# A change to a kernel

A Trainium2 kernel in raw Bass. Each change is traced through the code before it is run; then its result is given, and at the end why.

## The inputs

From the reference program:

~~~python
D_MODEL = 1024
BATCH = 1
SEQ = 512
DEPTH = 1
HEAD_DIM = 64
HEADS_PER_GROUP = 4
DILATION_GROUPS = ((128, 1), (512, 4), (2048, 16))
N_GROUPS = len(DILATION_GROUPS)
N_ATTN_HEADS = N_GROUPS * HEADS_PER_GROUP
ATTN_WIDTH = N_ATTN_HEADS * HEAD_DIM
ATTN_OUT_WIDTH = HEADS_PER_GROUP * HEAD_DIM
QUERY_BLOCK = 128
CONV_WIDTH = D_MODEL // 2
CONV_KERNEL = 31
N_BRANCHES = 2
SPLIT_POINTS = (ATTN_WIDTH, 2 * ATTN_WIDTH, 3 * ATTN_WIDTH, 3 * ATTN_WIDTH + 2 * CONV_WIDTH)
IN_COLS = 3 * ATTN_WIDTH + 2 * CONV_WIDTH + N_BRANCHES * D_MODEL
N_BUCKETS = 32
MAX_DISTANCE = 2048
N_EXPERTS = 16
N_EXPERT_GROUPS = 4
EXPERTS_PER_GROUP = N_EXPERTS // N_EXPERT_GROUPS
TOP_K = 2
D_FF_EXPERT = D_MODEL
MOE_BLOCK = 128
ALPHA = (2 * DEPTH) ** 0.25
BETA = (8 * DEPTH) ** -0.25
LN_EPS = 1e-5
kernel_name = "hybrid_dilated_attn_conformer_grouped_moe_deepnorm"
_drawn_inputs = setup_inputs
def setup_inputs(seed: int = 0) -> dict:
    key = jax.random.key(seed)
    ks = jax.random.split(key, 18)
    f32 = jnp.float32
    def nrm(k, shape, fan_in, scale=1.0):
        return jax.random.normal(k, shape, f32) * (scale * fan_in ** -0.5)
    def gain(k, shape):
        return 1.0 + 0.02 * jax.random.normal(k, shape, f32)
    def small(k, shape):
        return 0.02 * jax.random.normal(k, shape, f32)
    x = jax.random.normal(ks[0], (BATCH, SEQ, D_MODEL), f32)
    w_in = nrm(ks[1], (DEPTH, D_MODEL, IN_COLS), D_MODEL)
    w_in = w_in.at[..., 2 * ATTN_WIDTH:3 * ATTN_WIDTH].multiply(BETA)
    return {
        "x": x,
        "w_in": w_in,
        "w_attn_out": nrm(ks[2], (DEPTH, ATTN_OUT_WIDTH, D_MODEL), ATTN_OUT_WIDTH),
        "w_conv_out": nrm(ks[3], (DEPTH, CONV_WIDTH, D_MODEL), CONV_WIDTH),
        "w_o": nrm(ks[4], (DEPTH, D_MODEL, D_MODEL), D_MODEL, BETA),
        "conv_w": nrm(ks[5], (DEPTH, CONV_KERNEL, CONV_WIDTH), CONV_KERNEL),
        "conv_b": small(ks[6], (DEPTH, CONV_WIDTH)),
        "conv_ln_g": gain(ks[7], (DEPTH, CONV_WIDTH)),
        "conv_ln_b": small(ks[8], (DEPTH, CONV_WIDTH)),
        "ln_mix_g": gain(ks[9], (DEPTH, D_MODEL)),
        "ln_mix_b": small(ks[10], (DEPTH, D_MODEL)),
        "expert_w_gate_up": nrm(ks[11], (DEPTH, N_EXPERTS, D_MODEL, 2 * D_FF_EXPERT), D_MODEL, BETA),
        "expert_w_down": nrm(ks[12], (DEPTH, N_EXPERTS, D_FF_EXPERT, D_MODEL), D_FF_EXPERT, BETA),
        "ln_ffn_g": gain(ks[13], (DEPTH, D_MODEL)),
        "ln_ffn_b": small(ks[14], (DEPTH, D_MODEL)),
        "router_w": nrm(ks[15], (D_MODEL, N_EXPERTS), D_MODEL),
        "rel_bias": 0.5 * jax.random.normal(ks[16], (N_BUCKETS, N_ATTN_HEADS), f32),
    }
def setup_inputs(seed=0):
    import zlib
    import numpy as np
    out = dict(_drawn_inputs(seed))
    spreads = {}
    factors = {'conv_b': 6.404,
     'conv_ln_g': 25.363,
     'conv_ln_b': 64.631,
     'ln_ffn_g': 20.876,
     'ln_ffn_b': 21.752,
     'rel_bias': 20.761,
     'ln_mix_b': 2.702,
     'w_attn_out': 3.86}
    for name, (base, spread) in spreads.items():
        noise = np.random.default_rng([zlib.crc32(name.encode()), seed]).standard_normal(out[name].shape)
        drawn = base * np.exp(spread * noise) if base else spread * noise
        out[name] = __import__('jax').numpy.asarray(drawn.astype(out[name].dtype))
    for name, factor in factors.items():
        out[name] = (out[name] * factor).astype(out[name].dtype)
    return out
~~~

## The kernel

This version passes the check below. Parts that the changes do not touch are left out, as marked.

~~~python
from contextlib import ExitStack
import math
import numpy as np
import concourse.bass as bass
from concourse import mybir
F32 = mybir.dt.float32
F32R = mybir.dt.float32r
I32 = mybir.dt.int32
ALU = mybir.AluOpType
ACT = mybir.ActivationFunctionType
AX = mybir.AxisListType
P = 128
D = 1024
S = 512
NT = S // P
KT = D // P
# ... lines 17 to 20 left out
GW = HPG * HD
AW = NG * GW
CW = D // 2
# ... lines 24 to 27 left out
NE = 16
EG = 4
FF = D
# ... lines 31 to 34 left out
CH = 2048
CC = CH // KT
RM, HM = 3, 2
RE = 16
# ... lines 39 to 41 left out
GU, DN = 8, 4
TAB = 32
MAXOV = TAB - 1 - NE
HALF = P // 2
STRIP = 32
# ... lines 47 to 55 left out
STEPS = [(i, half) for i in range(FIXED) for half in ((None,) if SHARE[i] <= 3 else (0, 1))]
# ... lines 57 to 61 left out
def ring_slot(p):
    return None if p in EARLY else (p - sum(q < p for q in EARLY)) % RE
def freed_by(p):
    return max(q for q in range(p) if ring_slot(q) == ring_slot(p))
# ... lines 66 to 68 left out
    i, half = STEPS[j]
# ... lines 70 to 76 left out
def chunk_places():
    gate, down, at = [], [], 0
    for j, (i, half) in enumerate(STEPS):
# ... lines 80 to 87 left out
GATE_AT, DOWN_AT, STATIC = chunk_places()
LATER_AT = GATE_AT[2] + GU
SPLIT = {GATE_AT[j] + c for j, (_, half) in enumerate(STEPS) if half is not None for c in range(gates(half))}
LATE = STATIC - 12 * FIXED
LATE_SLOTS = [ring_slot(STATIC - RE + k) for k in range(12)]
REST_SLOTS = [ring_slot(STATIC - DN + k) for k in range(DN)]
PRESUM = 2
LATE_BANK = 5
def mixer_chunks():
    q0, k0, v0, u0, g0 = 0, AW, 2 * AW, 3 * AW, 3 * AW + 2 * CW
    out = []
    for half in range(2):
# ... lines 100 to 103 left out
    out += [("in", g0 + D + c * CC) for c in range(4)]
# ... lines 105 to 109 left out
NM = len(CHUNKS)
# ... lines 111 to 120 left out
STEP_UNIT = {s: u for u, s in enumerate(UNIT_STEP)}
# ... lines 122 to 148 left out
def build(nc, x, w_attn_out, w_conv_out, w_o, ln_mix_g, ln_mix_b, expert_w_gate_up, expert_w_down,
# ... lines 150 to 152 left out
    with ctx:
# ... lines 154 to 166 left out
        x1 = at("x1", [P, NT, D], F32, 88)
# ... lines 168 to 183 left out
        lnm = at("lnm", [P, D], F32, 112)
        csil = at("csil", [P, 2, S], F32, 128)
        RAW_KB = (184.5, 160, 168.5, 176.5, 152, 40, 48, 32, 0, 16, 56, 72, 64, 80, 8, 24)
        raw_e = [at(f"raw_e{s}", [P, CH], F32, RAW_KB[s]) for s in range(RE)]
        raw_0 = at("raw_0", [P, CH], F32, 112)
        raw_1 = [at(f"raw_1{k}", [P, D], F32, (120, 148)[k]) for k in range(2)]
        gate_0 = at("gate_0", [P, CH], F32, 137)
        gate_1 = [at(f"gate_1{k}", [P, D], F32, (104, 124)[k]) for k in range(2)]
        xe = [at(f"xe{s}", [P, D], F32, (104, 108)[s]) for s in range(2)]
        xe2 = at("xe2", [HALF, D], F32, 112)
        ye2 = at("ye2", [HALF, D], F32, 112)
        ye = [at(f"ye{s}", [P, D], F32, (116, 120)[s]) for s in range(2)]
# ... lines 196 to 206 left out
        x1T = [at("x1T0", [P, D], F32, 128), at("x1T1", [P, D], F32, 132)]
# ... lines 208 to 212 left out
        yt = [at(f"yt{t}", [P, 2, D], F32, RAW_KB[REST_SLOTS[t]]) for t in range(NT)]
        ot = [at(f"ot{t}", [P, D], F32, 32 + 4 * t) for t in range(NT)]
        lnf = at("lnf", [P, 2, D], F32, RAW_KB[6])
        small = [194.5]
        def tiny(name, shape, dt=F32):
            n = int(np.prod(shape[1:])) * 4
# ... lines 219 to 284 left out
        ps = ctx.enter_context(nc.psum_tensor("ps", [P, 8, S], F32)).ap()
        x1n = nc.dram_tensor("x1n", [S, D], F32).ap()
        yd = nc.dram_tensor("yd", [2 * S, D], F32).ap()
        slotd = nc.dram_tensor("slotd", [P * TAB, 3], I32).ap()
        raw_in_m = [sem(f"raw_in_m{s}") for s in range(RM)]
        SHARED = {5: 1, 6: 2, 7: 0}
        raw_in = [raw_in_m[SHARED[s]] if s in SHARED else sem(f"raw_in{s}") for s in range(RE)]
        M_USES = [len(range(SHARED[s], NM, RM)) if s in SHARED else 0 for s in range(RE)]
# ... lines 293 to 300 left out
        cleared, ahead_in, yd_clear, last_in, last_ready = (
            sem(n) for n in ("cleared", "ahead_in", "yd_clear", "last_in", "last_ready"))
# ... lines 303 to 313 left out
        cT_done, cstat, cnorm, cb_T, c_silu, c_hi, c_ready = (
            sem(n) for n in ("cT_done", "cstat", "cnorm", "cb_T", "c_silu", "c_hi", "c_ready"))
        sig1, sig0 = sem("sig1"), sem("sig0")
        mcv, mga, merged_sum, m_hi, m_ready = (sem(n) for n in ("mcv", "mga", "merged_sum", "m_hi", "m_ready"))
        xr_in, wo_done, wo_used, lnv, x1_ready = (
            sem(n) for n in ("xr_in", "wo_done", "wo_used", "lnv", "x1_ready"))
        z_half, x1_T, x1T_sb, logits, rv, r_exp, sel_ready, rank_mm, tables = (
            sem(n) for n in ("z_half", "x1_T", "x1T_sb", "logits", "rv", "r_exp", "sel_ready", "rank_mm", "tables"))
        newton, residual = sem("newton"), sem("residual")
        lg_strips, lg_sb = sem("lg_strips"), sem("lg_sb")
        ln1_scaled, ln1_gain = sem("ln1_scaled"), sem("ln1_gain")
        rwv, rw_sum, nmr_ready = sem("rwv"), sem("rw_sum"), sem("nmr_ready")
        row_T, row_sb, x1n_out = (sem(n) for n in ("row_T", "row_sb", "x1n_out"))
        diag_ready, sum_ready, fin_last, presum = (
            sem(n) for n in ("diag_ready", "sum_ready", "fin_last", "presum"))
        pool_set, lnf_in = sem("pool_set"), sem("lnf_in")
        idv, sel_blk, idx_mm = (sem(n) for n in ("idv", "sel_blk", "idx_mm"))
        xe_in = [sem(f"xe_in{s}") for s in range(2)]
        xe_late, second, xe_T, xt_ready = (sem(n) for n in ("xe_late", "second", "xe_T", "xt_ready"))
        silu_done, he_ready, he_T, hT_ready = (sem(n) for n in ("silu_done", "he_ready", "he_T", "hT_ready"))
        yc_ready, ye_ready, y_late, ye_free = (sem(n) for n in ("yc_ready", "ye_ready", "y_late", "ye_free"))
        y_out = [sem(f"y_out{s}") for s in range(2)]
        slots_in, pidx = sem("slots_in"), sem("pidx")
        steps_begun = sem("steps_begun")
        fin_s, fv, fin_ready, lgv, crstd, lrstd, frstd, csd, lsd, fsd = (
            sem(n) for n in ("fin_s", "fv", "fin_ready", "lgv", "crstd", "lrstd", "frstd", "csd", "lsd", "fsd"))
        out_st = sem("out_st")
        wco_v = w_conv_out.rearrange("a (k p) c -> p (a k) c", p=P)
# ... lines 342 to 348 stand in the diff
        x1n_v = x1n.rearrange("(t p) d -> t p d", p=P)
        yd_v = yd.rearrange("(t p k) d -> t p k d", p=P, k=2)
        def mixer_source(n):
            kind, c = CHUNKS[n]
            if kind in ("in", "vpair"):
                return w_in_chunks[n].rearrange("p (k c) -> p k c", k=KT if kind == "in" else 4)
            if kind == "conv":
                return wco_v[:, :, c * 512:(c + 1) * 512]
            if kind == "attn":
                return wao_v
            return wo_v[:, 2 * c:2 * c + 2, :]
        def in_tiles(tile, n):
            kind, _ = CHUNKS[n]
            k = {"in": KT, "vpair": 4, "conv": CT, "attn": 2, "o": 2}[kind]
            return tile.rearrange("p (k c) -> p k c", k=k)
        def rows_of(i):
            n = slots_of(i)
            flat = xt_strip[i % 2] if isinstance(i, int) else xt_strip[1]
            return flat[:, 0:KT * n].rearrange("p (k c) -> p k c", c=n)
        def wide_rows(i, g, o):
            tile = ye[i % 2] if g < 4 else ye2
            return tile[g % 4 * STRIP:(g % 4 + 1) * STRIP, o * 256:(o + 1) * 256]
        def by_row(units):
            return units.rearrange("r n (c p k) -> r (n c) k p", c=2, k=2)
        def by_tile(units):
            return units.rearrange("r n (c k p) -> r (n c) k p", c=2, k=2)
        SUM_BANK = (6, 4, 0, 2)
        def last_piece(g, o):
            first = o // 2 * HALF + g * STRIP
            dst = ye_last[first:first + STRIP, o % 2 * 256:(o % 2 + 1) * 256]
            src = ps[o * STRIP:(o + 1) * STRIP, LATE_BANK, g * 256:(g + 1) * 256]
# ... lines 380 to 401 stand in the diff
            def load(p, src):
                sp.wait_ge(chunk_used, freed_by(p) + 1)
                if p in SPLIT:
                    fetch_half(ring_slot(p), src)
                else:
                    fetch(ring_slot(p), src)
            def load_late(p, slot, src):
                sp.wait_ge(chunk_used, p - 11)
                fetch(slot, src)
            early = [wgu_v[0, c] for c in range(GU)] + [wgu_v[1, c] for c in range(GU)]
            early += [wdn_v[0, c] for c in range(DN - LATER)]
            def fetch_ring(slot):
                fetch(slot, early[[p for p in range(RE + AHEAD - LATER) if ring_slot(p) == slot][0]])
            first = in_tiles(raw_m[0], 0)
            for p, (k0, k1) in enumerate(PIECES):
                sp.dma_start(xr[:, k0:k1], x_columns[k0:k1].rearrange("k p s -> p k s")).then_inc(x_in[p], 16)
                sp.dma_start(first[:, k0:k1], mixer_source(0)[:, k0:k1]
                             ).then_inc(front_in[p] if p < len(front_in) else raw_in_m[0], 16)
            for n in range(1, NM):
                if n >= RM:
                    sp.wait_ge(lo_ready, n - RM + 1)
                if n == 2:
                    sp.dma_start(ident, c_square[0]).then_inc(sq_in, 16)
                if n == 12:
                    fetch_ring(0)
                if n == 23:
                    sp.wait_ge(cb_T, CT)
# ... lines 429 to 438 left out
            for k in range(2):
                sp.dma_start(gate_1[k], early[EARLY[0]][:, k * D:(k + 1) * D]).then_inc(gate_in[0], 16)
            sp.dma_start(raw_0, wdn_v[0, DN - LATER]).then_inc(ahead_in, 16)
            for k in range(2):
                sp.dma_start(raw_1[k], wdn_v[0, DN - 1, :, k * D:(k + 1) * D]).then_inc(ahead_in, 16)
            for slot in (5, 6, 7):
                sp.wait_ge(lo_ready, NM - 7 + slot)
                fetch_ring(slot)
            sp.wait_ge(wo_used, 2)
            for slot in (8, 9):
                fetch_ring(slot)
            sp.wait_ge(wo_used, 3)
            for slot in (10, 11):
                fetch_ring(slot)
            sp.wait_ge(wo_done, NT + 1)
            for slot in range(12, RE):
                fetch_ring(slot)
# ... lines 456 to 467 left out
            nblk = sp.value_load(eti[0:1, TAB:TAB + 1], min_val=0, max_val=MAXOV) + NE
            with sp.Fori(FIXED, nblk) as i:
                cur = sp.value_load(eti[0:1, bass.ds(i, 1)], min_val=0, max_val=NE - 1)
                prev = sp.value_load(eti[0:1, bass.ds(i - 1, 1)], min_val=0, max_val=NE - 1)
# ... lines 472 to 475 left out
            final = sp.value_load(eti[0:1, bass.ds(nblk - 1, 1)], min_val=0, max_val=NE - 1)
            def read_back(t):
                sp.dma_start(yt[t], yd_v[t]).then_inc(token_in[t], 16)
            for c in range(DN - 1):
                load_late(nblk * 12 + LATE + c, LATE_SLOTS[c], down_source(final, c))
            sp.wait_ge(y_out[0], FIXED // 2 * 16)
            sp.wait_ge(y_out[1], FIXED // 2 * 16)
            sp.wait_ge(y_late, (nblk - FIXED) * 16)
            sp.wait_ge(second, 32)
            read_back(0)
            load_late(nblk * 12 + LATE + DN - 1, LATE_SLOTS[DN - 1], down_source(final, DN - 1))
            read_back(1)
            sp.wait_ge(chunk_used, nblk * 12 + LATE)
            for j, v in enumerate((ln_ffn_g, ln_ffn_b)):
                sp.dma_start(lnf[:, j], bass.AP(v.tensor, 0, [[0, P], [1, D]])).then_inc(lnf_in, 16)
            for t in range(PRESUM, NT):
# ... lines 492 to 500 left out
        def _(pool):
# ... lines 502 to 523 left out
            def fetch_rows(dst, index, table, done):
                pool.indirect_dma_start(dst, None, table, bass.IndirectOffsetOnAxis(index, 0),
                                        bounds_check=S - 1, oob_is_err=False).then_inc(done, 16)
            def store_rows(index, src, done):
                pool.indirect_dma_start(yd, bass.IndirectOffsetOnAxis(index, 0), src, None,
# ... lines 529 to 537 left out
            def scatter(i):
                n = min(slots_of(i), P)
                pool.wait_ge(ye_ready, i + 1)
# ... lines 541 to 543 left out
                elif i == WIDE + 1:
                    pool.wait_ge(second, 32)
                    pool.dma_start(lnm, bass.AP(ln_mix_g.tensor, 0, [[0, P], [1, D]])).then_inc(ln_in, 16)
                elif i == WIDE + 3:
                    pool.wait_ge(ln1_gain, NT)
                    pool.dma_start(lnm, bass.AP(ln_mix_b.tensor, 0, [[0, P], [1, D]])).then_inc(ln_in, 16)
# ... lines 550 to 562 left out
            nblk = pool.value_load(eti[0:1, TAB:TAB + 1], min_val=0, max_val=MAXOV) + NE
            pool.wait_ge(y_out[0], FIXED // 2 * 16)
            pool.sem_inc(ye_free, 1)
            def store_last(i, copies):
                pool.tensor_copy(sidx[0:HALF], slots[0:HALF, bass.ds(3 * i + 1, 1)]).then_inc(pidx, 1)
                pool.wait_ge(ye_ready, i + 1)
# ... lines 569 to 575 left out
            for side in range(2):
                pool.dma_start(last_slots[side * HALF:(side + 1) * HALF],
                               slotd.rearrange("(s i) c -> i s c", s=P)[bass.ds(nblk - 1, 1), 0:HALF]
                               .rearrange("a s c -> (a s) c")).then_inc(last_in, 16)
            with pool.Fori(FIXED, nblk) as i:
                pool.wait_ge(xe_T, i)
                pool.sem_inc(steps_begun, 1)
                pool.tensor_copy(gidx[0:HALF], slots[0:HALF, bass.ds(3 * i + 3, 1)]).then_inc(pidx, 1)
# ... lines 584 to 593 left out
        def _(pe):
            def with_hi(dst, a1, b1, a2, b2, first):
                pe.matmul(dst, a1, b1, start=first, stop=False)
                pe.matmul(dst, a2, b2, start=False, stop=False)
            def with_lo(dst, a, b, last):
                return pe.matmul(dst, a, b, start=False, stop=last)
# ... lines 600 to 602 left out
            def first_chunk():
                h_, l_ = in_tiles(hi_m[0], 0), in_tiles(lo_m[0], 0)
                sides = [slice(c * P, (c + 1) * P) for c in range(2)]
                for p, (k0, k1) in enumerate(PIECES):
# ... lines 607 to 609 left out
                    for k in range(k0, k1):
                        for c, cols in enumerate(sides):
                            pe.matmul(ps[:, c], h_[:, k, cols], xh[:, k], start=(k == 0), stop=False)
                    pe.wait_ge(xl_ready, p + 1)
                    for k in range(k0, k1):
                        for c, cols in enumerate(sides):
                            pe.matmul(ps[:, c], h_[:, k, cols], xl[:, k], start=False, stop=False)
                    pe.wait_ge(lo_ready if last else front_lo, 1 if last else p + 1)
                    for k in range(k0, k1):
                        for c, cols in enumerate(sides):
                            mm = pe.matmul(ps[:, c], l_[:, k, cols], xh[:, k], start=False, stop=(k == KT - 1))
# ... lines 621 to 626 left out
                if u >= 1:
                    pe.wait_ge(s_add, u)
                if u == 0:
                    pe.wait_ge(glu_done, CT)
                for a in range(2):
                    for m in range(2):
                        q = qk[a * HD:(a + 1) * HD, g % 2, 0, m]
                        k = qk[a * HD:(a + 1) * HD, g % 2, 1, m]
                        keys = k[:, (i - 1) * P:(i + 1) * P] if w > P else tokens(k, g, i)
                        mm = pe.matmul(ps[:, 2 + a, m * w:(m + 1) * w], tokens(q, g, i), keys, start=True, stop=True)
                mm.then_inc(att_s, 1)
            def transpose_probs(u):
                g, i = divmod(u, NT)
                w = 2 * P if g == 0 and i > 0 else P
                pe.wait_ge(att_p, u + 1)
                if u >= 1:
                    pe.wait_ge(pt_evac, u)
                for kt in range(w // P):
                    for a in range(2):
                        for m in range(2):
                            mm = pe.transpose(ps[:, 4 + kt, (2 * a + m) * P:(2 * a + m + 1) * P],
                                              sc[:, u % 2, a, m, kt * P:(kt + 1) * P], ident)
                mm.then_inc(att_t, 1)
            def weighted_values(u):
                g, i = divmod(u, NT)
                tiles = [i - 1, i] if g == 0 and i > 0 else [i]
                pe.wait_ge(pt_evac, u + 1)
# ... lines 654 to 663 stand in the diff
                                           start=(n == 0), stop=(n == len(tiles) - 1))
                mm.then_inc(att_o, 1)
            def values_half(i, part):
                n = PAIR + part
                h_, l_ = in_tiles(hi_m[n % HM], n), in_tiles(lo_m[n % HM], n)
                if i == 0:
                    pe.wait_ge(hi_ready, n + 1)
                for kk in range(4):
                    k = 4 * part + kk
                    with_hi(ps[:, i % 2], tokens(xh[:, k], 1, i), h_[:, kk], tokens(xl[:, k], 1, i), h_[:, kk], k == 0)
                if i == 0:
                    pe.wait_ge(lo_ready, n + 1)
                for kk in range(4):
                    k = 4 * part + kk
                    mm = with_lo(ps[:, i % 2], tokens(xh[:, k], 1, i), l_[:, kk], k == KT - 1)
                return mm
            def values_pair(s):
                i = s - 18
                if i % 2 == 0:
                    pe.wait_ge(proj_evac, s - 9)
                    values_half(i, 0)
                    pe.wait_ge(proj_evac, s - 8)
                    values_half(i + 1, 0).then_inc(pair_used, 1)
                values_half(i, 1).then_inc(proj_done, 1)
            first_chunk()
            pe.wait_ge(sq_in, 16)
            for s in range(2, 58):
# ... lines 691 to 753 left out
                if s in (12, 13):
                    g, half = 0, s - 12
                    for q in range(2):
                        i = 2 * half + q
                        dst = ps[:, bank, q * GW:(q + 1) * GW]
                        for k in range(KT):
                            with_hi(dst, tokens(xh[:, k], g, i), h_[:, k], tokens(xl[:, k], g, i), h_[:, k], k == 0)
                        if first and q == 0:
                            pe.wait_ge(lo_ready, n + 1)
                        for k in range(KT):
                            mm = with_lo(dst, tokens(xh[:, k], g, i), l_[:, k], k == KT - 1)
                elif s < 42:
                    cols = slice((s % 2) * P, (s % 2 + 1) * P)
                    for k in range(KT):
                        with_hi(ps[:, bank], h_[:, k, cols], xh[:, k], h_[:, k, cols], xl[:, k], k == 0)
                    if first:
                        pe.wait_ge(lo_ready, n + 1)
                    for k in range(KT):
                        mm = with_lo(ps[:, bank], l_[:, k, cols], xh[:, k], k == KT - 1)
                elif s < 50:
                    if s == 42:
                        pe.wait_ge(c_ready, CT)
                    cols = slice((s - 42) % 4 * P, ((s - 42) % 4 + 1) * P)
                    for k in range(CT):
                        with_hi(ps[:, bank], h_[:, k, cols], ch[:, k], h_[:, k, cols], cl[:, k], k == 0)
                    if first:
                        pe.wait_ge(lo_ready, n + 1)
                    for k in range(CT):
                        mm = with_lo(ps[:, bank], l_[:, k, cols], ch[:, k], k == CT - 1)
                else:
                    if s == 50:
                        pe.wait_ge(aT_ready, 2)
                    cols = slice((s - 50) * P, (s - 49) * P)
                    for k in range(2):
                        with_hi(ps[:, bank], h_[:, k, cols], aTh[:, k], h_[:, k, cols], aTl[:, k], k == 0)
                    if first:
                        pe.wait_ge(lo_ready, n + 1)
                    for k in range(2):
                        mm = with_lo(ps[:, bank], l_[:, k, cols], aTh[:, k], k == 1)
# ... lines 793 to 819 left out
            for place, (c, t) in enumerate(order):
# ... lines 821 to 885 left out
                                           x1[:, t, half * 512:(half + 1) * 512], start=(t == 0), stop=(t == NT - 1))
                mm.then_inc(row_T, 1)
            def turn_rows(b):
                pe.wait_ge(row_sb, (1, 2, 3, 5)[b])
                pe.transpose(ps[:, 5 + b // 2 * 2, b * P:(b + 1) * P], pick[:, b * P:(b + 1) * P], ident).then_inc(row_T, 1)
            def lookup(t):
                mm = pe.matmul(ps[:, 4, 0:2], pe_sel[:, 1, t], vt[:, t], start=(t == 0), stop=(t == NT - 1))
                if t == NT - 1:
                    mm.then_inc(idx_mm, 1)
            def transpose_rows(i, done):
                n = min(slots_of(i), P)
                if not (isinstance(done, int) and done == 0):
                    pe.wait_ge(hT_ready, done)
                if isinstance(i, int):
                    pe.wait_ge(xe_in[i % 2], (i + 1) // 2 * 16)
                else:
                    pe.wait_ge(xe_late, (i - FIXED + 1) * 16)
                    pe.sem_inc(steps_begun, 1)
                src = xe[i % 2] if isinstance(i, int) else xe[1]
                for k in range(KT):
                    mm = pe.transpose(ps[:, 6 + k // 4, k % 4 * n:(k % 4 + 1) * n], src[0:n, k * P:(k + 1) * P],
                                      ident[0:n, 0:n])
                if isinstance(i, int) and i == WIDE:
                    pe.wait_ge(second, 16)
                    for k in range(KT):
                        mm = pe.transpose(ps[:, 5, k * HALF:(k + 1) * HALF], xe2[:, k * P:(k + 1) * P],
                                          ident[0:HALF, 0:HALF])
# ... lines 913 to 918 stand in the diff
                        mm = pe.matmul(ps[at_, bank + g], xt[:, c, g * STRIP:(g + 1) * STRIP],
                                       cols[s], start=(c == 0), stop=(c == GU - 1))
                mm.then_inc(chunk_used, 1)
            def half_gate_chunk(i, c, w, xt, bank):
                for k in (2 * c, 2 * c + 1):
                    for g in range(strips_of(i)):
                        for s in range(4):
                            at_ = slice(s * STRIP, (s + 1) * STRIP)
                            col = k % 2 * D + s * 256
                            mm = pe.matmul(ps[at_, bank + g // 2, g % 2 * 256:(g % 2 + 1) * 256],
                                           xt[:, k, g * STRIP:(g + 1) * STRIP], w[:, col:col + 256],
                                           start=(k == 0 and g % 2 == 0), stop=(k == KT - 1), skip_group_check=True)
                mm.then_inc(chunk_used, 1)
            def down_chunk(i, c, w, h):
                for g in range(strips_of(i)):
                    for k in range(2):
                        for o in range(2):
                            at_ = slice((2 * k + o) * STRIP, (2 * k + o + 1) * STRIP)
                            kk = 2 * c + k
                            mm = pe.matmul(ps[at_, g], h[:, g, kk % 4, kk // 4],
                                           w[k][:, o * 512:(o + 1) * 512],
                                           start=(c == 0), stop=(c == DN - 1))
                mm.then_inc(chunk_used, 1)
            def last_down_chunk(c, w, h):
                for k in (2 * c, 2 * c + 1):
                    for g in range(SHARE[FIXED]):
                        for s in range(4):
                            at_ = slice(s * STRIP, (s + 1) * STRIP)
                            col = k % 2 * D + s * 256
# ... lines 948 to 951 left out
            def half_down_chunk(i, half, c, w, h):
                for k in (2 * c, 2 * c + 1):
                    for g in range(strips_of(i)):
                        for s in range(4):
                            at_ = slice(s * STRIP, (s + 1) * STRIP)
                            col = k % 2 * D + s * 256
# ... lines 958 to 972 left out
            def first_block():
# ... lines 974 to 979 left out
                for c in range(GU):
# ... lines 981 to 989 left out
                    else:
                        pe.wait_ge(raw_in[ring_slot(c)], landed(c))
                        w = [raw_e[ring_slot(c)]]
# ... lines 993 to 1003 left out
            def gate_up(j, between=None, behind=None):
# ... lines 1005 to 1008 left out
                for c in range(gates(half)):
                    p = GATE_AT[j] + c
                    slot = ring_slot(p)
                    pe.wait_ge(raw_in[slot], landed(p))
                    if half is None:
                        gate_chunk(i, c, [raw_e[slot]], rows_of(i), gate_bank(j))
                    else:
                        half_gate_chunk(i, c, raw_e[slot], rows_of(i), gate_bank(j))
# ... lines 1017 to 1019 left out
                    behind()
                if half != 0 and i + 1 < FIXED:
                    transpose_rows(i + 1, j)
            def first_down():
                pe.wait_ge(hT_ready, 1)
                for c in range(DN - LATER):
                    p = DOWN_AT[0] + c
                    w = raw_e[ring_slot(p)]
                    pe.wait_ge(raw_in[ring_slot(p)], landed(p))
                    down_chunk(0, c, [w[:, 0:D], w[:, D:]], hT[0])
            def rest_of_first_down():
                pe.wait_ge(ahead_in, 48)
                down_chunk(0, DN - LATER, [raw_0[:, 0:D], raw_0[:, D:]], hT[0])
                down_chunk(0, DN - 1, raw_1, hT[0])
            def down(j):
                i, half = STEPS[j]
                pe.wait_ge(hT_ready, j + 1)
                if i > 0 and half != 1:
                    pe.wait_ge(ye_ready, i)
                for c in range(downs(half)):
                    p = DOWN_AT[j] + c
                    slot = ring_slot(p)
                    pe.wait_ge(raw_in[slot], landed(p))
                    parts = [raw_e[slot][:, 0:D], raw_e[slot][:, D:]]
                    if half is None:
                        down_chunk(i, c, parts, hT[j % 2])
                    else:
                        half_down_chunk(i, half, c, raw_e[slot], hT[j % 2])
# ... lines 1048 to 1055 stand in the diff
                for c in range(GU):
                    slot = LATE_SLOTS[DN + c]
                    pe.wait_ge(raw_in[slot], (i - FIXED + USES[slot] + 1) * 16)
                    gate_chunk(i, c, [raw_e[slot]], rows_of(i), gate_bank(i))
            def late_down_chunk(i, c):
                slot = LATE_SLOTS[c]
                pe.wait_ge(raw_in[slot], (i + 1 - FIXED + USES[slot] + 1) * 16)
                last_down_chunk(c, raw_e[slot], hT[0])
            def late_down(i):
                pe.wait_ge(hT_ready, i + EXTRA + 1)
                for c in range(DN):
                    late_down_chunk(i, c)
            first_block()
            gate_up(1, lambda: transpose_hidden(0, 1))
            first_down()
            gate_up(2, lambda: transpose_hidden(1, 2), rest_of_first_down)
            down(1)
            for j in range(3, len(STEPS)):
                gate_up(j)
                down(j - 1)
            pe.wait_ge(tables, 2)
            nblk = pe.value_load(eti[0:1, TAB:TAB + 1], min_val=0, max_val=MAXOV) + NE
            with pe.Fori(FIXED, nblk) as i:
                transpose_hidden(i - 1 + EXTRA, i - 1)
                transpose_rows(i, i + EXTRA)
                late_down(i - 1)
                late_gate_up(i)
                pe.wait_ge(ye_ready, i)
            def add_residual(t, halves=(0, 1)):
                for half in halves:
                    pe.matmul(ps[:, SUM_BANK[t] + half], ident, x1[:, t, half * 512:(half + 1) * 512],
                              start=True, stop=False)
            def add_rows(t, rows, stationary):
                for half in range(2):
                    pe.matmul(ps[:, SUM_BANK[t] + half], stationary, rows[:, half * 512:(half + 1) * 512],
                              start=False, stop=False)
            def add_last(t):
                for half in range(2):
                    at_ = slice(half * HALF, (half + 1) * HALF)
                    pe.matmul(ps[:, SUM_BANK[t] + half], last_pick[at_, t], ye_last[at_], start=False, stop=True
                              ).then_inc(sum_ready, 1)
            pe.wait_ge(residual, NT)
            add_residual(PRESUM)
            transpose_hidden(nblk - 1 + EXTRA, nblk - 1)
            add_residual(NT - 1)
# ... lines 1101 to 1114 stand in the diff
                    add_rows(t, yt[t][:, 1], gate_diag[:, 1, t])
                add_last(t)
        @block.scalar
        def _(act):
            def cut(n):
                act.wait_ge(raw_in_m[n % RM], 16 * (n // RM + 1))
                if n == PAIR + HM:
                    act.wait_ge(pair_used, 2)
                elif HM <= n < 24 + HM:
                    act.wait_ge(proj_done, STEP_END[n - HM] + 1)
                elif n >= HM:
                    act.wait_ge(wo_used, n - HM - 23)
                act.activation(hi_m[n % HM], raw_m[n % RM], ACT.Copy).then_inc(hi_ready, 1)
            def deviation(t, wait, n, done):
                act.wait_ge(wait, n)
                act.activation(sd[:, t], mv[:, t, 1:2], ACT.Sqrt, bias=cst[:, 36:37]).then_inc(done, 1)
            act.wait_ge(pool_set, 1)
            act.activation(warm, ones[:, 0:1], ACT.Copy)
            for p, (k0, k1) in enumerate(PIECES):
                last = p == len(PIECES) - 1
                act.wait_ge(x_in[p], 16)
                act.activation(xh[:, k0:k1], xr[:, k0:k1], ACT.Copy).then_inc(xh_ready, 1)
                act.wait_ge(raw_in_m[0] if last else front_in[p], 16)
                act.activation(hi_m[0][:, k0 * CC:k1 * CC], raw_m[0][:, k0 * CC:k1 * CC], ACT.Copy
                               ).then_inc(hi_ready if last else front_hi, 1)
            def evacuate(s):
                act.wait_ge(proj_done, s + 1)
# ... lines 1142 to 1183 left out
            def outputs_T(u):
                g, i = divmod(u, NT)
                act.wait_ge(att_o, u + 1)
                src = ps[:, 6, 0:2 * P].rearrange("p (m c) -> p m c", m=2)
                act.activation(tokens(oT[:, g], g, i), src, ACT.Copy).then_inc(o_evac, 1)
# ... lines 1189 to 1290 left out
            def rows(i):
                act.wait_ge(xe_T, i)
                n = min(slots_of(i), P)
                dst = rows_of(i)
                for k in range(KT):
                    ins = act.activation(dst[:, k, 0:n], ps[:, 6 + k // 4, k % 4 * n:(k % 4 + 1) * n], ACT.Identity,
                                         scale=gb[:, 0, k:k + 1], bias=gb[:, 1, k:k + 1])
                if isinstance(i, int) and i == WIDE:
                    for k in range(KT):
                        ins = act.activation(dst[:, k, P:P + HALF], ps[:, 5, k * HALF:(k + 1) * HALF], ACT.Identity,
                                             scale=gb[:, 0, k:k + 1], bias=gb[:, 1, k:k + 1])
                ins.then_inc(xt_ready, 1)
            def output(i, used):
                n = strips_of(i)
                act.wait_ge(chunk_used, used)
                if not (isinstance(i, int) and i == 0):
                    act.wait_ge(ye_ready, i)
# ... lines 1308 to 1352 left out
            nblk = act.value_load(eti[0:1, TAB:TAB + 1], min_val=0, max_val=MAXOV) + NE
            with act.Fori(FIXED, nblk) as i:
# ... lines 1355 to 1358 left out
            act.wait_ge(chunk_used, nblk * 12)
            act.wait_ge(y_out[1], FIXED // 2 * 16)
            for g in range(SHARE[FIXED]):
                for o in range(4):
                    dst, src = last_piece(g, o)
                    ins = act.activation(dst, src, ACT.Copy)
            ins.then_inc(ye_ready, 1)
# ... lines 1366 to 1372 left out
        def _(dve):
# ... lines 1374 to 1390 left out
            def conv(ops):
                for j, k in ops:
                    t = conv_at[0]
                    w = cwt[:, j, k:k + 1]
                    src = hg[:, j, k:k + S]
                    if k == 0:
# ... lines 1397 to 1399 left out
                        dve.tensor_scalar(cacc[:, j], src, w, cwt[:, j, TAPS:TAPS + 1], ALU.mult, ALU.add).then_inc(conv_op, 1)
                    else:
                        dve.wait_ge(conv_op, t - 1)
                        dve.scalar_tensor_tensor(cacc[:, j], src, w, cacc[:, j], ALU.mult, ALU.add).then_inc(conv_op, 1)
# ... lines 1404 to 1406 left out
            for p, (k0, k1) in enumerate(PIECES):
# ... lines 1408 to 1414 left out
            def add_bias(u):
# ... lines 1416 to 1422 left out
                dst = sc[:, u % 2, :, :, 0:w]
                bias = bm12[:, g - 1] if g else bm if w > P else bm[:, :, :, P:2 * P]
                src = ps[:, 2:4, 0:2 * w].rearrange("p a (m w) -> p a m w", m=2)
                dve.tensor_tensor(dst, src, bias, ALU.add).then_inc(s_add, 1)
                dve.wait_ge(s_add, u + 1)
                dve.tensor_reduce(nmx[:, u].rearrange("p (a m) -> p a m", a=2), dst, AX.X, ALU.max, negate=True
# ... lines 1429 to 1446 left out
            for s in range(59):
# ... lines 1448 to 1454 left out
                taps = CONV_PLAN.get(s, [])
# ... lines 1456 to 1461 left out
                if s == 22:
                    dve.wait_ge(small_in, 96)
                    rwb = dest.rearrange("p a t e -> p (a t) e")[:, 0:KT]
                    for j, prod in enumerate((rwg, rwb)):
# ... lines 1466 to 1468 left out
                    for j, prod in enumerate((rwg, rwb)):
                        dve.tensor_reduce(rsum[:, j], prod.rearrange("p k e -> p e k"), AX.X, ALU.add).then_inc(rwv, 1)
                if s == 26:
                    dve.wait_ge(rw_sum, 1)
                    dve.tensor_scalar(rsum[:, 0], ps[:, 7, 0:NE], 1.0 / D, None, ALU.mult).then_inc(rwv, 1)
# ... lines 1474 to 1604 left out
            for t in range(NT):
# ... lines 1606 to 1611 left out
                else:
                    scaled_logits(0)
                    token_duels(0, 1)
                    for half in range(2):
                        dve.wait_ge(wo_done, NT + half)
                        cols = x1[:, t, half * 512:(half + 1) * 512]
                        dve.scalar_tensor_tensor(cols, cols, ALPHA, ps[:, 2 * t + half], ALU.mult, ALU.add
# ... lines 1619 to 1623 left out
                        dve.bn_stats(stats[:, t, half], cols).then_inc(lnv, 1)
# ... lines 1625 to 1656 left out
            def gate_weights():
                for k, oh in enumerate((oh1, oh2)):
# ... lines 1659 to 1692 left out
            def slot_addresses():
# ... lines 1694 to 1708 left out
                for k, oh in enumerate((oh1, oh2)):
# ... lines 1710 to 1776 left out
            def hidden(j):
                n = banks_of(j)
                dve.wait_ge(he_T, j + 1)
                dst = hT[j % 2] if isinstance(j, int) else hT[0]
                dve.tensor_copy(dst[:, 0:n].rearrange("p g b h c -> p (g b h c)"), two_banks(6)[:, 0:n * 256]
                                ).then_inc(hT_ready, 1)
            def output(i, used=None):
                n = strips_of(i)
                dst = ye[i % 2] if isinstance(i, int) else ye[0]
# ... lines 1786 to 1799 left out
                elif n <= 3:
                    for g in range(n):
                        for o in range(2):
                            at_ = slice(o * STRIP, (o + 1) * STRIP)
                            ins = dve.tensor_tensor(dst[g * STRIP:(g + 1) * STRIP, o * 512:(o + 1) * 512],
# ... lines 1805 to 1810 left out
                ins.then_inc(ye_ready, 1)
# ... lines 1812 to 1822 left out
            def gate_diagonals():
                dve.wait_ge(x1_ready, NT)
                for k in range(2):
                    for t in range(PRESUM, NT):
# ... lines 1827 to 1854 left out
            nblk = dve.value_load(eti[0:1, TAB:TAB + 1], min_val=0, max_val=MAXOV) + NE
            with dve.Fori(FIXED, nblk) as i:
# ... lines 1857 to 1867 left out
            ins.then_inc(last_ready, 1)
            dve.wait_ge(residual, NT)
            for t in range(PRESUM):
                dve.wait_ge(token_in[t], 16)
                for k in range(2):
                    if k == 1:
                        dve.wait_ge(presum, 2 * t + 1)
                    dve.scalar_tensor_tensor(x1[:, t], yt[t][:, k], gwt[:, k, t:t + 1], x1[:, t], ALU.mult, ALU.add
                                             ).then_inc(presum, 1)
# ... lines 1877 to 1888 left out
def bucket(dist):
# ... lines 1890 to 1892 left out
    v = np.log(np.float32(dist) / np.float32(exact)) / np.float32(math.log(MAXDIST / exact)) * np.float32(NBUCKET - exact)
    return min(exact + int(v), NBUCKET - 1)
def constants():
    sq = np.zeros((5, P, P), np.float32)
    sq[0] = np.eye(P)
    sq[1] = np.triu(np.ones((P, P)), 1)
    sq[2] = np.arange(P)
    sq[3, :, 0:16] = np.arange(16)
    tok = np.arange(NT)[None, :] * P + np.arange(P)[:, None]
    sq[3, :, 16:20] = tok + 1
    for place, at in enumerate(BY_PLACE):
        sq[3, :, 40 + place] = at
        sq[3, :, 96 + place] = slots_of(at)
    sq[3, :, 56:72] = 15 - np.arange(16)
# ... lines 1907 to 1911 left out
    sq[3, :, 88:95] = HALF * np.arange(7)
    sq[3, :, 24:28] = np.arange(4)
    sq[3, :, 36] = EPS
    for s in range(4):
        sq[3, s * STRIP:s * STRIP + NE, 112:128] = np.eye(NE)
# ... lines 1917 to 1920 left out
def bias_places():
    places = np.full((NG, GTW), NBUCKET)
    for g, dil in enumerate(DIL):
# ... lines 1924 to 1934 left out
def bias_rows(rel_bias):
    table = np.concatenate([np.asarray(rel_bias), np.full((1, NG * HPG), NEG, np.float32)])
    places, p = bias_places(), np.arange(P)[:, None]
    near = places[0][P - 1 - p + np.arange(2 * P)]
    tiles = [table[near, a + 2 * m] for a in range(2) for m in range(2)]
    for g in (1, 2):
        far = places[g][2 * P - 1 - p + np.arange(P)]
        tiles += [table[far, g * HPG + a + 2 * m] for a in range(2) for m in range(2)]
    return np.concatenate(tiles, axis=1)
def chunk_rows(w_in):
    by_tile = np.asarray(w_in)[0].reshape(KT, P, -1)
    chunks = []
    for kind, c in CHUNKS:
        if kind == "in":
            part = by_tile[:, :, c:c + CC]
        elif kind == "vpair":
            part = by_tile[4 * c:4 * c + 4, :, 2 * AW + GW:3 * AW]
        else:
            break
        chunks.append(part.transpose(1, 0, 2).reshape(P, CH))
    return np.stack(chunks)
_INS = ["x", "w_attn_out", "w_conv_out", "w_o", "ln_mix_g", "ln_mix_b", "expert_w_gate_up", "expert_w_down",
        "ln_ffn_g", "ln_ffn_b", "router_w"]
def kernel(**inputs):
    import concourse.bacc as bacc
    from concourse.bass_utils import run_bass_kernel_spmd
    nc = bacc.Bacc("TRN2", target_bir_lowering=False, num_devices=1)
    arrays, args = {}, []
    columns = np.stack([np.asarray(inputs[n]).reshape(KT, P).T for n in ("ln_mix_g", "ln_mix_b")], axis=1)
    taps = np.concatenate([np.asarray(inputs[n]).reshape(-1, CW) for n in ("conv_w", "conv_b", "conv_ln_g", "conv_ln_b")])
    laid_out = [("c_square", constants()), ("ln_mix_columns", columns),
                ("x_columns", np.asarray(inputs["x"])[0].T.reshape(KT, P, S)),
# ... lines 1967 to 1973 stand in the diff
    args.append(nc.dram_tensor("out_0", (1, S, D), F32, kind="ExternalOutput").ap())
    build(nc, *args)
    r = run_bass_kernel_spmd(nc, [arrays], core_ids=[0])
    return r.results[0]["out_0"]
~~~

## The check

Each version is built for the chip and then run in the instruction-level simulator with its race detector on. The run must end, and the outputs must be finite and agree with the reference within bounds. A version can fail by a data race, a semaphore race, a deadlock, NaN or inf, wrong values, a read of memory that it has not written, or a refusal by the build. The simulator fills memory that was never written with NaN and refuses most reads of bytes that still belong to an earlier tile.

## Change 1, to the kernel above

~~~diff
--- before.py
+++ after.py
@@ -342,7 +342,7 @@
         wao_v = w_attn_out.rearrange("a (k p) c -> p (a k) c", p=P)
         wo_v = w_o.rearrange("a (k p) c -> p (a k) c", p=P)
         wgu_v = expert_w_gate_up.rearrange("a e (k p) c -> (a e) k p c", p=P)
-        wgh_v = expert_w_gate_up.rearrange("a e (j k p) (t h c) -> (a e) h j p k t c", p=P, k=2, t=2, h=2)
+        wgh_v = expert_w_gate_up.rearrange("a e (j k p) (h c) -> (a e) h j p k c", p=P, k=2, h=2)
         wdn_v = expert_w_down.rearrange("a e (c p k) n -> (a e) c p (k n)", p=P, k=2)
         x_v = x.rearrange("b (t p) d -> p (b t) d", p=P)
         out_v = out.rearrange("b (t p) d -> (b t) p d", p=P)
@@ -380,22 +380,20 @@
             return dst, src
         def landed(p):
             s = ring_slot(p)
-            return 16 * (M_USES[s] + sum(1 + (q in SPLIT) for q in range(p + 1) if ring_slot(q) == s))
+            return 16 * (M_USES[s] + sum(ring_slot(q) == s for q in range(p + 1)))
         block = ctx.enter_context(nc.Block())
         @block.sync
         def _(sp):
             def fetch(slot, src):
                 sp.dma_start(raw_e[slot], src).then_inc(raw_in[slot], 16)
             def fetch_half(slot, src):
-                dst = raw_e[slot].rearrange("p (k t c) -> p k t c", k=2, t=2)
-                for k in range(2):
-                    sp.dma_start(dst[:, k], src[:, k]).then_inc(raw_in[slot], 16)
+                sp.dma_start(raw_e[slot].rearrange("p (k c) -> p k c", k=2), src).then_inc(raw_in[slot], 16)
             def gate_source(e, half, c):
                 if isinstance(e, int):
                     return wgu_v[e, c] if half is None else wgh_v[e, half, c]
                 if half is None:
                     return wgu_v[bass.ds(e, 1)].rearrange("a c p n -> (a c) p n")[c]
-                return wgh_v[bass.ds(e, 1)].rearrange("a h j p k t c -> (a h) j p k t c")[half][c]
+                return wgh_v[bass.ds(e, 1)].rearrange("a h j p k c -> (a h) j p k c")[half][c]
             def down_source(e, c):
                 return wdn_v[e, c] if isinstance(e, int) else wdn_v[bass.ds(e, 1)].rearrange(
                     "a c p n -> (a c) p n")[c]
@@ -654,10 +652,10 @@
                 pe.wait_ge(proj_evac, (6, 14, 14)[g])
                 if u >= 1:
                     pe.wait_ge(o_evac, u)
-                for a in range(2):
-                    for m in range(2):
-                        h = 2 * m + a
-                        for n, kt in enumerate(tiles):
+                for m in range(2):
+                    for n, kt in enumerate(tiles):
+                        for a in range(2):
+                            h = 2 * m + a
                             mm = pe.matmul(ps[a * HD:(a + 1) * HD, 6, m * P:(m + 1) * P],
                                            vv[g][:, kt, h * HD:(h + 1) * HD],
                                            pT[:, n * S + (2 * a + m) * P:n * S + (2 * a + m + 1) * P],
@@ -913,6 +911,7 @@
                 mm.then_inc(xe_T, 1)
             def gate_chunk(i, c, w, xt, bank):
                 cols = [part[:, q * 512:(q + 1) * 512] for part in w for q in range(4 // len(w))]
+                cols = [cols[0], cols[2], cols[1], cols[3]]
                 for g in range(strips_of(i)):
                     for s in range(4):
                         at_ = slice(s * STRIP, (s + 1) * STRIP)
@@ -1048,8 +1047,7 @@
                     if c == downs(half) - 2 and j + 2 < len(STEPS):
                         following, part = STEPS[j + 1]
                         transpose_hidden(j + 1, following if part == 0 else min(following + 1, FIXED - 1))
-            USES = [M_USES[s] + sum(1 + (q in SPLIT) for q in range(STATIC) if ring_slot(q) == s)
-                    for s in range(RE)]
+            USES = [M_USES[s] + sum(ring_slot(q) == s for q in range(STATIC)) for s in range(RE)]
             def late_gate_up(i):
                 pe.wait_ge(xt_ready, i)
                 pe.wait_ge(he_ready, i + EXTRA)
@@ -1101,14 +1099,13 @@
             pe.wait_ge(hT_ready, nblk + EXTRA)
             for c in range(DN):
                 late_down_chunk(nblk - 1, c)
+            for t in range(PRESUM):
+                pe.wait_ge(presum, 2 * t + 2)
+                add_residual(t)
+            pe.wait_ge(last_ready, 1)
+            pe.wait_ge(ye_ready, nblk)
             for t in range(NT):
-                if t < PRESUM:
-                    pe.wait_ge(presum, 2 * t + 2)
-                    add_residual(t)
-                    if t == 0:
-                        pe.wait_ge(last_ready, 1)
-                        pe.wait_ge(ye_ready, nblk)
-                else:
+                if t >= PRESUM:
                     pe.wait_ge(diag_ready, 1)
                     pe.wait_ge(token_in[t], 16)
                     add_rows(t, yt[t][:, 0], gate_diag[:, 0, t])
@@ -1967,7 +1964,9 @@
                 ("w_in_chunks", chunk_rows(inputs["w_in"])),
                 ("conv_columns", taps.reshape(TAPS + 3, CT, P).transpose(2, 1, 0)),
                 ("bias_tiles", bias_rows(inputs["rel_bias"]))]
-    for name, a in [(n, inputs[n]) for n in _INS] + laid_out:
+    gate_up = np.asarray(inputs["expert_w_gate_up"]).reshape(1, NE, D, 2, 2, FF // 2).transpose(0, 1, 2, 4, 3, 5)
+    arranged = {"expert_w_gate_up": gate_up.reshape(1, NE, D, 2 * FF)}
+    for name, a in [(n, arranged.get(n, inputs[n])) for n in _INS] + laid_out:
         a = np.ascontiguousarray(a)
         arrays[f"in_{name}"] = a
         args.append(nc.dram_tensor(f"in_{name}", a.shape, mybir.dt.from_np(a.dtype), kind="ExternalInput").ap())
~~~

### Trace

1. The diff, hunk by hunk:
   - (a) `wgh_v` loses its `t` axis.
   - (b) `landed` counts one DMA per chunk on `raw_in[slot]`. `fetch_half` becomes one DMA into `raw_e[slot]`, and `gate_source` follows the new axes.
   - (c) `weighted_values` changes loop order from a, m, n to m, n, a on PSUM bank 6.
   - (d) `gate_chunk` permutes its four 512-column blocks.
   - (e) `USES` drops the SPLIT term.
   - (f) The PE tail hoists `add_residual(0)` and `add_residual(1)` above the `last_ready` and `ye_ready` waits. It touches SUM_BANK banks 6, 7, 4 and 5.
   - (g) The host permutes the columns of `expert_w_gate_up`.

2. Host layout (g). `reshape(1, NE, D, 2, 2, FF // 2).transpose(0, 1, 2, 4, 3, 5)` turns columns (t, h, c) into (h, t, c) with c = 512. A row is now h0t0, h0t1, h1t0, h1t1. The total is 2·2·512 = 2048 = `2 * FF`, so the shape is unchanged. The name goes only to `wgu_v` and `wgh_v` among the printed uses.

3. Half chunks (a, b). With h=2 over 2048, c is 1024, which is t0 then t1 of that half. The source row p, tile k has shape [128, 2, 1024], and the destination `"p (k c) -> p k c"` with k=2 is also [128, 2, 1024]. Element (k, t, c) lands at k·1024 + t·512 + c, which is where the old four-axis destination put it. `half_gate_chunk` reads `col = k % 2 * D + s * 256`: s=0,1 give gate columns and s=2,3 give up columns, as before. In the runtime-indexed branch, the `a` of size 1 merges with `h` as before. The source strides are p: 2048, k: 128·2048, c: 1. The layout agrees.

4. Whole chunks (d). Could the full-width path read permuted columns? For `[raw_e[slot]]`, `cols` starts as h0t0, h0t1, h1t0, h1t1. Picking indices 0, 2, 1, 3 gives t0h0, t0h1, t1h0, t1h1. These are the old columns 0, 512, 1024, 1536 for s = 0..3. The two-part case gives two blocks per part: `gate_1[0]` holds the first 1024 columns and `gate_1[1]` the rest, so the same permutation holds. PSUM placement and the down weights therefore see the old order.

5. Semaphore totals (b, e). A split chunk formerly gave 32 and now gives 16. `landed(p)` becomes 16·(M_USES + loads of the slot up to p). The first occupant of a ring slot with M_USES 0 waits for 16, the next for 32, whether split or whole. The late wait `(i - FIXED + USES[slot] + 1) * 16` at i = FIXED needs one increment more than the static total. `load` allows a new fetch only after `chunk_used` reaches `freed_by(p) + 1`, so one load per slot is in flight. The early loads use plain `fetch` and always counted 16, which matches. The arithmetic closes.

6. Attention (c). Does interleaving a=0 and a=1 clear a partial sum? Outputs sit on partitions 0–63 and 64–127 of bank 6. The Trainium skill's "PSUM — Partial Sum Buffer" says `first_mm` clears the bank only on the quadrants written. With two tiles, the order within each half is m0n0 start, m0n1 stop, m1n0 start, m1n1 stop, exactly as in the old loop. With one tile, each matmul is its own group. Groups open on different quadrants of one bank already occur in `gate_chunk`, where four strips stay open across c. The final `mm` is still a=1, m=1, the last in program order, and matmuls complete in that order, so `att_o` is sound.

7. Tail (f), old order. At t=0 the PE waited for presum 2, added residual 0, waited for `last_ready` 1 and `ye_ready` nblk, then ran `add_last(0)`. Only afterwards, at t=1, did it wait for presum 4 and write residual 1. The new order writes both residuals first.

8. Banks of those writes. `SUM_BANK = (6, 4, 0, 2)` and `add_residual` targets `SUM_BANK[t] + half`. For t=0 these are banks 6 and 7. For t=1 they are banks 4 and 5, full 512 columns, all 128 partitions, `start=True`. `LATE_BANK = 5`, and `last_piece` gives `src = ps[o*STRIP:(o+1)*STRIP, LATE_BANK, g*256:(g+1)*256]`. With o = 0..3 and g up to `SHARE[FIXED]`, ACT reads the final block's down result from bank 5 in all four quadrants.

9. What orders that read against the new write? ACT waits `chunk_used` ≥ nblk·12, reached by the last `late_down_chunk`, and `y_out[1]`. It then copies each piece and increments `ye_ready` on the last copy. The PE's first wait for that count is `pe.wait_ge(ye_ready, nblk)`, now after `add_residual(1)`. Its loop wait only reached i = nblk−1 at most.

10. Could `presum` ≥ 4 carry the order instead? DVE's increments follow `last_ready`, `residual`, and `token_in[0]` and `token_in[1]`. Those read-backs on SP wait for `y_out`, `y_late` (nblk−FIXED)·16, `second`, and, for `token_in[1]`, a `load_late` whose wait is `chunk_used` ≥ p−11 with p = nblk·12+LATE+3. These name stores of earlier blocks and chunk progress, not ACT's copy of bank 5. The DVE lines just before `last_ready` are left out; no printed line has DVE wait for ACT's final `ye_ready`. The last block is gathered from `ye_last` directly through `add_last`, so no DRAM round trip supplies the edge either.

11. Concrete schedule: presum is already 4 when the last down chunk issues. The PE then runs two matmuls into banks 6 and 7, one into bank 4 and one into bank 5, while ACT is released by the last down matmul and starts several copies of bank 5. The Trainium skill's PSUM page says a TensorE write and a ScalarE read on one bank × quadrant at once is a collision, and neither side waits. The same bytes are also overwritten by x1 rows. The suspicion stands.

12. Banks 6 and 7 for residual 0 keep their previous position before the two waits. Bank 4 carries no part of `last_piece`. Neither adds a fault on the printed lines.

13. Weighing: the weight rearrangement, DMA counts and attention order all close. The exposed access is `add_residual(1)` on bank 5, unordered with ACT's evacuation. A wrong output could follow from it, but the race detector should meet the missing order first. The forecast is a data race; the residual doubt is an unseen DVE wait.

Verdict before the run: it fails with a data race (chance of passing: 5 in 100).

### Result

The version failed with a data race.

~~~text
PsumBankConflict: PSUM bank conflict (core 0): PE WRITE(ps) and the earlier Activation READ(ps) both use PSUM bank 5, partitions 0-31, and nothing orders them: the earlier instruction is Activation instruction #401 and engine PE is only synchronized with Activation instructions through #395.
Prior Instruction I-7716 : ACT Activation out=[dt.float32@ye_last_112_set+16384:[[512, 32], [1, 256]]] in=[dt.float32@ps_set+2816:[[4096, 32], [1, 256]], 0, 1, 0] func=ActivationFunctionType.Copy 
Current Instruction I-6951 :  PE Matmult out=[dt.float32@ps_set+2560:[[4096, 128], [1, 512]]] in=[dt.float32@x1_60_set+1536:[[4096, 128], [1, 512]], dt.float32@ident_139_set:[[128, 128], [1, 128]]] start_tensor_calc=True stop_tensor_calc=False tile_size=(128, 128) tile_position=(0, 0) 
  Fi
~~~

## Trying a fix

Steps 8 and 9 found it: PE's write at `ps` 2560 from `x1` 1536 is `add_residual(1)`, half 1; Activation #401 reads 2816, `last_piece(1, 0)`. PE is synchronized through #395 only. Only bank 5 must follow `pe.wait_ge(ye_ready, nblk)`, so half 0 stays hoisted.

~~~diff
--- before.py
+++ after.py
@@ -1102,7 +1102,8 @@
             for t in range(PRESUM):
                 pe.wait_ge(presum, 2 * t + 2)
-                add_residual(t)
+                add_residual(t, (0, 1) if t == 0 else (0,))
             pe.wait_ge(last_ready, 1)
             pe.wait_ge(ye_ready, nblk)
+            add_residual(1, (1,))
             for t in range(NT):
                 if t >= PRESUM:
~~~

The bank 5 write now follows the Activation copies through `ye_ready`, and still precedes `add_last(1)`, so its sum keeps its start matmul. Banks 6, 7 and 4 stay hoisted; the run named only half 1, which PE issues after them. No count changes. The remaining risk is a wrong value from the weight layout or attention order, which the early stop could hide; steps 2 to 6 make that small. Chance of passing: 92 in 100.

The patched version passed the check.

The run confirms that ordering half 1 of residual 1 behind `pe.wait_ge(ye_ready, nblk)` suffices for this check; it was not run on a chip. The patch cures the fault. It takes back the earlier place of that one matmul, which could also stand after `add_last(0)`. Half 0 of residual 1 keeps its hoisted place. Residual 0 stood before both waits already in the first version, so the words "Banks 6, 7 and 4 stay hoisted" above hold for bank 4 alone. That no other engine still uses bank 4 at that point rests partly on left-out lines, such as those of `gate_bank`; the passing run bears it out for this check. The passing run exercises the weight layout, DMA counts and attention order together, so no hunk is proven alone.

## Why change 1 failed

Before the change, residual 1 ran at t=1, after the waits made at t=0, and that order protected the copies. The deciding rule is in the Trainium skill's "PSUM — Partial Sum Buffer": a TensorE write and a ScalarE read of one bank and quadrant must not overlap, and the hardware does not stall them. An overlap on a chip would raise an error and can return wrong data. Chip behaviour: not run.

The trace in hindsight. The forecast of a data race was right, and steps 8 and 9 decided it. Step 1 is false in "hoists `add_residual(0)` and `add_residual(1)`": `add_residual(0)` already ran before both waits, so only `add_residual(1)` moved across them; steps 7 and 12 state this correctly. Step 10 left open whether unprinted DVE lines order the copies; the failing run settles that they do not. Step 4 relies on left-out lines for how `gate_1` reaches `gate_chunk`, and step 5 on partly left-out ring helpers. The patched version keeps the weight layout, DMA counts and attention order, so those doubts are settled for this check.

To carry over. When a PSUM access is moved above a semaphore wait, work out its bank and quadrants for every trip, including offsets such as `+ half`, and find which other engine's access to that bank and quadrant the wait kept apart from it.
